# A change to a kernel

A Trainium2 kernel in raw Bass. Each change is traced through the code before it is run; then its result is given, and at the end why.

## The inputs

From the reference program:

~~~python
D_MODEL = 1024
BATCH = 1
SEQ = 512
DEPTH = 2
D_CONV = D_MODEL
CONV_WIDTH = 3
RET_HEADS = 4
RET_QK_DIM = 128
RET_V_DIM = 256
RET_QK = RET_HEADS * RET_QK_DIM
RET_V = RET_HEADS * RET_V_DIM
CHUNK = 128
ROPE_BASE = 10000.0
D_FF = 4 * D_MODEL
EPS = 1e-6
MAX_START = 1024
IN_SIZES = (D_CONV, D_CONV, D_CONV, RET_QK, RET_QK, RET_V, RET_V, D_MODEL, D_MODEL)
D_IN = 3 * D_CONV + 2 * RET_QK + 2 * RET_V + 2 * D_MODEL
DEPTH_2 = 1
GRID_W = 64
CTX_LEN = 256
N_MIXERS = 2
N_MOD = 6
NORM_EPS = 1e-6
NA_HEADS = 16
NA_HEAD_DIM = D_MODEL // NA_HEADS
NA_WIN_H = 8
NA_WIN_W = 16
HY_FILTER_WIDTH = 64
HY_EMB_DIM = 33
HY_BANDS = (HY_EMB_DIM - 1) // 2
HY_SHORT_WIDTH = 3
HY_DECAY_TARGET = 1e-2
HY_SHORT_DECAY_PCT = 0.3
HY_LONG_DECAY_PCT = 1.5
D_FF_2 = 2816
FFN_CONV_WIDTH = 3
_drawn_inputs = setup_inputs
def setup_inputs(seed=0):
    out = dict(first_inputs(seed))
    for name, value in second_inputs(seed + 1).items():
        if name != "x":
            out[name + "_2"] = value
    return out
def setup_inputs(seed=0):
    import zlib
    import numpy as np
    out = dict(_drawn_inputs(seed))
    spreads = {}
    factors = {'ret_norm': 6.576,
     'norm_final': 2.727,
     'l0_norm1_2': 7.842,
     'l0_na_q_gain_2': 8.0,
     'l0_na_k_gain_2': 8.0,
     'l0_na_rpb_2': 8.0,
     'l0_ffn_conv_b_2': 31.567,
     'l0_norm2_2': 8.0}
    for name, (base, spread) in spreads.items():
        noise = np.random.default_rng([zlib.crc32(name.encode()), seed]).standard_normal(out[name].shape)
        drawn = base * np.exp(spread * noise) if base else spread * noise
        out[name] = __import__('jax').numpy.asarray(drawn.astype(out[name].dtype))
    for name, factor in factors.items():
        out[name] = (out[name] * factor).astype(out[name].dtype)
    return out
~~~

## The kernel

This version passes the check below. Parts that the changes do not touch are left out, as marked.

~~~python
from contextlib import ExitStack
import numpy as np
import concourse.bass as bass
from concourse import mybir
F32 = mybir.dt.float32
F32R = mybir.dt.float32r
I32 = mybir.dt.int32
ACT = mybir.ActivationFunctionType
ALU = mybir.AluOpType
AX_X = mybir.AxisListType.X
P = 128
D = 1024
DT = D // P
S = 512
# ... lines 15 to 19 left out
RH, RQK, RV = 4, 128, 256
TOK = S // P
# ... lines 22 to 26 left out
QK_JOBS = 2 * RH
V_JOBS = RH * RV // P
G_JOBS = RH * RV // P
# ... lines 30 to 56 left out
MOD_TILES = 6 * DT
# ... lines 58 to 64 left out
CTX = 256
GRID_W, GRID_H = 64, S // 64
# ... lines 67 to 69 left out
TILES = NH // 2
STEPS = TOK
KEYS = 256
# ... lines 73 to 76 left out
MASKS = sum(REAL_KEYS)
# ... lines 78 to 85 left out
V_STARTS = [0, 64, 192, 320, 384]
# ... lines 87 to 121 left out
PARAMS = -(-(PAR_COND + 2 * DT) // 8) * 8
# ... lines 123 to 129 left out
def build(nc, x, ctx_in, weights, mod_weights, params, positions, decay, key_mask, rpb, block_ones, ident, out):
    ROUNDS = weights.shape[0] // RING
    X_PARTS, X_PART = DT // 2, 2
    LATE = 2
    ctx = ExitStack()
    with ctx:
        sem = lambda name: ctx.enter_context(nc.semaphore(name))
        KB = 1024
        base = -(-nc.sbuf_base // 64) * 64
        def at(name, offset, shape, dt=F32):
            return nc.alloc_sbuf_tensor_at(name, [P, *shape], dt, offset=base + offset)
# ... lines 141 to 143 left out
        X = at("X", 0, [DT, S])
        H_hi, H_lo, Hf, Hlf = pair("H", 16 * KB)
        A_hi, A_lo, Af, Alf = pair("A", 48 * KB)
# ... lines 147 to 151 left out
        decay_sb = at("decay_sb", 192 * KB, [RH, S])
        rope = at("rope", 200 * KB, [2, S])
        par = at("par", 204 * KB, [PARAMS])
        ones = at("ones", 204 * KB + 4 * PARAMS, [P])
        mod = at("mod", 204 * KB + 4 * PARAMS + 512, [2 * MOD_TILES])
        cond = at("cond", 204 * KB + 4 * PARAMS + 512 + 8 * MOD_TILES, [DT, 2])
        eps = at("eps", 204 * KB + 4 * PARAMS + 512 + 8 * MOD_TILES + 64, [1])
# ... lines 159 to 162 left out
        token_rstd = at("token_rstd", 211 * KB, [2 * TOK])
        early = at("early", 212 * KB, [2 * EARLY_G, S])
        root_of = lambda h: Alf[:, RH + h, :]
# ... lines 166 to 172 left out
        E = at("E", 104 * KB, [4, S])
        ROOT, SUMSQ = 2, 3
# ... lines 175 to 179 left out
        V_hi = at("V_hi", 80 * KB, [TOK, RH * RV], F32R)
        V_lo = at("V_lo", 96 * KB, [TOK, RH * RV], F32R)
# ... lines 182 to 196 left out
        k_lo_f = at("k_lo_f", 110 * KB, [2 * HEAD_KEYS + S - CTX])
        v_sb = at("v_sb", 116 * KB, [2, 7, P])
        prob = at("prob", 123 * KB, [2, S])
        pt = at("pt", 127 * KB, [2, 4, 2, P])
        toeplitz = at("toeplitz", 135 * KB, [2, REACH])
        mask_sb = at("mask_sb", 137 * KB, [MASKS])
        block_sb = at("block_sb", 137 * KB + 4 * MASKS, [P])
        ident_sb = at("ident_sb", 221 * KB, [P])
        sq_q = at("sq_q", 137 * KB + 4 * (MASKS + 2 * P), [S])
# ... lines 206 to 211 stand in the diff
        ctx_sum = at("ctx_sum", 218 * KB, [CTX])
        ctx_root = at("ctx_root", 219 * KB, [CTX])
        gated = at("gated", 192 * KB, [2, S + 2])
        conv = at("conv", 197 * KB, [2, S])
        gains = at("gains", 204 * KB + 4 * PARAMS + 512 + 8 * MOD_TILES + 128, [3 * DT + 8])
        stat = at("stat", 204 * KB + 4 * PARAMS + 512 + 8 * MOD_TILES + 256, [12])
        MIN, SUM, INV, IDLE = 0, 2, 4, 6
        CTX_BANK, SUM_BANK, SCORE_BANKS, TURN_BANK, OUT_BANK = 2, 3, (4, 5), 6, 7
# ... lines 220 to 226 stand in the diff
        w_loaded = [sem(f"w_loaded{q}") for q in range(RING)]
        w_hi_ready = sem("w_hi_ready")
        w_lo_ready = sem("w_lo_ready")
        jobs_done = sem("jobs_done")
        bank_free = sem("bank_free")
        tiles_ready = sem("tiles_ready")
        ev_ready = sem("ev_ready")
        ss_ready = sem("ss_ready")
        ms_ready = sem("ms_ready")
# ... lines 236 to 242 left out
        var_ready = sem("var_ready")
        squares_added = sem("squares_added")
# ... lines 245 to 248 left out
        dev_ready = sem("dev_ready")
# ... lines 250 to 282 left out
        late_loaded = sem("late_loaded")
# ... lines 284 to 287 left out
        hc_scaled = sem("hc_scaled")
        hc_high = sem("hc_high")
        hc_ready = sem("hc_ready")
        ctx_mm = sem("ctx_mm")
        sq_ready = {kind: sem(f"sq_{kind}_ready") for kind in ("kc", "k", "q")}
        raw_copied = {kind: sem(f"raw_{kind}_copied") for kind in ("kc", "k", "q")}
        sum_ready = {kind: sem(f"sum_{kind}_ready") for kind in ("kc", "k", "q")}
        root_ready = {kind: sem(f"root_{kind}_ready") for kind in ("kc", "k", "q")}
        item_ready = {kind: sem(f"item_{kind}_ready") for kind in ("kc", "k", "q")}
        vt_ready = sem("vt_ready")
# ... lines 298 to 303 stand in the diff
        exp_ready = sem("exp_ready")
        inv_ready = sem("inv_ready")
        prob_ready = sem("prob_ready")
        turned = sem("turned")
        pt_ready = sem("pt_ready")
        weighed = sem("weighed")
        o_split = sem("o_split")
        conv_ready = sem("conv_ready")
        out_stored = sem("out_stored")
        by_group = mod[:, :].rearrange("p (g s w) -> p g s w", s=MOD_GROUP, w=2)
# ... lines 314 to 335 left out
        def qk_place(job):
            return (job % 2) * RH + job // 2
        def v_columns(tile):
            return slice(tile // TOK * V_WIDE, (tile // TOK + 1) * V_WIDE)
# ... lines 340 to 347 left out
        def head_bias(head, kind):
            o = (head % BIAS_SLOTS) * BIAS_LEN + kind * KEYS
            own = bias[:, o:o + KEYS]
# ... lines 351 to 389 left out
        def _(pool):
            def low(n, q, hi=None, lo=None, first=False):
# ... lines 392 to 394 left out
                for c in range(V_WIDE if first else 0, BLK, LOW_COLS):
                    last = nc.gpsimd.tensor_tensor(lo[:, c:c + LOW_COLS], w_raw[:, q, c:c + LOW_COLS],
                                                   hi[:, c:c + LOW_COLS].bitcast(F32), ALU.subtract)
                last.then_inc(w_lo_ready, 1)
            def low_rounds(first, last):
                with pool.Fori(first, last) as i:
                    for q in range(RING):
                        low(i * RING + q, q)
            for n in range(RING):
                low(n, n, first=n < 2)
            for L in range(DEPTH):
                core = L * LAYER_JOBS + JOB_G + EARLY_G + RING - 1
                low_rounds(L * LAYER_JOBS // RING + (L == 0), core // RING)
                for n in range(core // RING * RING, core):
# ... lines 409 to 416 stand in the diff
            def head_biases(head):
                if head < 2:
                    pool.wait_ge(bias_cleared, 1)
                pool.wait_ge(toep_loaded[head % 2], (head // 2 + 1) * 16)
                if head >= BIAS_SLOTS:
                    T, a = divmod(head - BIAS_SLOTS, 2)
                    pool.wait_ge(min_ready, 2 * STEPS * T + 2 * (STEPS - 1) + a + 1)
                for kind in range(3):
                    n = REAL_KEYS[kind]
                    o = (head % BIAS_SLOTS) * BIAS_LEN + kind * KEYS + REAL[kind].start
                    t = TOEPLITZ_OFF[kind]
                    last = nc.gpsimd.tensor_tensor(
                        bias[:, o:o + n], mask_sb[:, MASK_OFF[kind]:MASK_OFF[kind] + n],
                        toeplitz[:, head % 2, t:t + n], ALU.subtract)
                last.then_inc(bias_ready, 1)
# ... lines 432 to 444 stand in the diff
            for q in range(2, RING):
                low(WO_JOB + RING + q, q)
            low_rounds(WO_ROUND + 2, ROUNDS)
        @block.tensor
        def _(pe):
            def product(dst, w, xs, start, stop):
                for a, (l, r) in enumerate(((0, 0), (0, 1), (1, 0))):
                    mm = nc.tensor.matmul(dst, w[l], xs[r], start=start and a == 0, stop=stop and a == 2)
                return mm
# ... lines 454 to 466 left out
            def norm_sum(v, by_token=False):
                pe.wait_ge(ss_ready, v + 1)
                if by_token:
                    if v:
                        pe.wait_ge(mod_reduced, v // 2 * FF_GROUPS)
                    for t in range(TOK):
                        nc.tensor.matmul(ps[:, TOKEN_BANK, 2 * t:2 * t + 2], E[:, SUMSQ, t * P:(t + 1) * P],
                                         ones[:, 0:2], start=True, stop=True)
                nc.tensor.matmul(ps[:, NORM_BANK, :], ones[:, :], E[:, SUMSQ, :], start=True,
                                 stop=True).then_inc(ms_ready, 1)
            def value_jobs(L, n0, tiles):
                pe.wait_ge(bank_free, n0 + RING)
                for i in range(V_JOBS // RING):
# ... lines 480 to 483 left out
                    for q in range(RING):
# ... lines 485 to 491 left out
                        for kk in range(V_TILES):
# ... lines 493 to 496 left out
                            for t in range(TOK):
                                mm = product(ps[:, i * TOK + t, :],
# ... lines 499 to 502 left out
            def attention(L, n):
                def g_job(m):
                    job(n + JOB_G + m, m % RING, H_hi, H_lo, L * LAYER_TILES + TILE_H,
                        bank=EARLY_BANKS[m] if m < EARLY_G else None)
                def scores(u):
                    h, j = divmod(u, TOK)
# ... lines 509 to 513 left out
                    product(ps[:, RET_BANKS[u % 3], 0:S - j * P], (A_hi[:, RH + h, k_tile], A_lo[:, RH + h, k_tile]),
                            (A_hi[:, h, j * P:S], A_lo[:, h, j * P:S]), True, True).then_inc(sc_ready, 1)
                def values(u):
                    h, j = divmod(u, TOK)
                    pe.wait_ge(st_ready, L * 16 + (u + 1))
                    if u == TOK:
                        pe.wait_ge(bank_free, n + JOB_G + EARLY_G + RING)
                    if j == 0 and h >= 2:
                        pe.wait_ge(o_copied, L * RH + (h - 1))
                    cols = S - j * P
                    for t in range(2):
                        v = slice((2 * h + t) * P, (2 * h + t + 1) * P)
                        mm = product(ps[:, O_BANKS[h % 2] + t, j * P:S], (V_hi[:, j, v], V_lo[:, j, v]),
# ... lines 527 to 536 stand in the diff
                scores(0)
                scores(1)
                g_job(1)
                for u in range(units):
# ... lines 541 to 553 stand in the diff
            pe.sem_inc(bank_free, RING)
            pe.sem_inc(mod_used, 1)
            for L in range(DEPTH):
                n = L * LAYER_JOBS
                tiles = L * LAYER_TILES
                value_jobs(L, n + JOB_V, tiles + TILE_H)
                jobs(n + JOB_QK, QK_JOBS, H_hi, H_lo, tiles + TILE_H)
                attention(L, n)
                jobs(n + JOB_CONV, CONV_JOBS, H_hi, H_lo, tiles + TILE_H)
                with pe.Fori(0, PAIR_JOBS // RING) as i:
# ... lines 564 to 575 left out
                for g in range(FF_GROUPS):
# ... lines 577 to 583 left out
                    elif L == DEPTH - 1 and g == FF_GROUPS - 1:
                        for m in range(DT):
                            job(ng + m, m % RING, H_hi, H_lo, tiles + TILE_H2)
                            if m == 3:
                                pe.wait_ge(ctx_ss_ready, 1)
                                nc.tensor.matmul(ps[:, NORM_BANK, 0:CTX], ones[:, :], ctx_sum[:, :], start=True,
# ... lines 590 to 600 left out
                    for s, src in enumerate(summed):
                        mm = nc.tensor.transpose(ps[:, MOD_BANK + s // TOK, s % TOK * P:(s % TOK + 1) * P], src,
# ... lines 603 to 607 left out
            def dense(T, kind, first, last):
                n = job_of(T, kind)
                if first == 0:
                    pe.wait_ge(w_lo_ready, n + 1)
                    if kind == "k" and T:
                        pe.wait_ge(sq_ready["q"], T)
                    if kind == "q" and T:
                        pe.wait_ge(vt_ready, 2 * T)
                    if kind == "v":
                        pe.wait_ge(sq_ready["k"], T + 1)
                for k in range(first, last):
                    if T == 0 and kind == "k":
                        pe.wait_ge(tiles_ready, ATT_TILE + (k + 1))
                    mm = product(ps[:, n % 2, :], weight_tiles(n, k), (H_hi[:, k, :], H_lo[:, k, :]),
                                 k == 0, k == DT - 1)
                if last == DT:
                    mm.then_inc(jobs_done, 1)
            def dense_ctx(T, kind):
                n = job_of(T, kind)
                pe.wait_ge(w_lo_ready, n + 1)
                if kind == "k":
                    pe.wait_ge(sq_ready["kc"], T)
# ... lines 630 to 633 left out
                elif T:
                    pe.wait_ge(root_ready["kc"], T + 1)
                dst = ctx_values(T) if kind == "v" else ps[:, CTX_BANK, 0:CTX]
                for k in range(DT):
                    if T == 0 and kind == "k":
                        pe.wait_ge(hc_ready, k + 1)
                    mm = product(dst, weight_tiles(n, k), (HC_hi[:, k, :], HC_lo[:, k, :]), k == 0, k == DT - 1)
                mm.then_inc(ctx_mm, 1)
            def head_sums(T, kind):
                pe.wait_ge(sq_ready[kind], T + 1)
                if kind == "kc":
                    dst, src = ctx_sums(T), sq_kc
                    pe.wait_ge(vt_ready, 2 * T)
                elif kind == "k":
                    dst, src = ps[:, SUM_BANK, :], sq_k
                    pe.wait_ge(v_ready, 2 * T)
                    if T == 0:
                        pe.wait_ge(root_ready["kc"], 1)
# ... lines 652 to 658 stand in the diff
                    pe.wait_ge(root_ready["q"], T + 1)
                else:
                    pe.wait_ge(v_ready, 2 * T + 1)
                for c, tile in enumerate(range(4) if part == 0 else range(4, 7)):
                    if tile < len(V_STARTS):
                        src = vt[:, V_STARTS[tile]:V_STARTS[tile] + P]
                    else:
                        src = vt_ctx[:, (tile - 5) * P:(tile - 4) * P]
                    mm = nc.tensor.transpose(ps[:, SUM_BANK, c * P:(c + 1) * P], src, ident_sb[:, :])
                mm.then_inc(v_mm, 1)
            def scores(g):
                T, i = divmod(g, STEPS)
                if i == 0:
                    for kind in ("k", "q", "kc"):
# ... lines 673 to 712 left out
            def output(m, first, last):
                if first == 0:
                    pe.wait_ge(w_lo_ready, WO_JOB + m + 1)
                    if m == 0:
                        pe.wait_ge(sq_ready["q"], TILES)
# ... lines 718 to 755 left out
            def split_sum(v, last, count):
                pe.wait_ge(ss_ready, v + 1)
                nc.tensor.matmul(ps[:, NORM_BANK, :], ones[:, :], E[:, SUMSQ, :], start=True, stop=False)
                pe.wait_ge(last, count)
                nc.tensor.matmul(ps[:, NORM_BANK, :], ones[:, :], E[:, 0, :], start=False,
# ... lines 761 to 766 left out
            nc.tensor.matmul(ps[:, TOKEN_BANK, :], ones[:, :], early[:, SUM1, :], start=True,
                             stop=True).then_inc(ms1_ready, 1)
            pe.wait_ge(late_loaded, 16 * LATE)
            dense_ctx(0, "v")
            head_sums(0, "kc")
            dense_ctx(1, "k")
            for k in range(DT):
                dense(0, "k", k, k + 1)
                dense(0, "q", k, k + 1)
            head_sums(0, "k")
            dense(0, "v", 0, DT)
            head_sums(0, "q")
            dense(1, "k", 0, DT)
            turn_values(0, 0)
            dense(1, "q", 0, 2)
            turn_values(0, 1)
            scores(0)
            dense(1, "q", 2, 3)
            head_sums(1, "kc")
            head_sums(1, "k")
            dense(1, "q", 3, 5)
            for t in range(TILES):
                T, after = t + 1, t + 2
                for p in range(STEPS):
                    g = STEPS * t + p
                    turn(g, 0)
                    if T < TILES:
                        if p == 0:
                            dense(T, "q", 5, 7)
                        if p == 1:
                            dense(T, "v", 3, 5)
                    if after < TILES:
                        if p == 2:
                            dense(after, "k", 2, 4)
                        if p == 3:
                            dense(after, "q", 0, 2)
# ... lines 803 to 813 left out
                    if t == TILES - 1 and p == 3:
                        output_ahead(0, 2)
                    turn(g, 1)
                    if g + 1 < TILES * STEPS:
                        scores(g + 1)
                    if t == TILES - 1 and p == 3:
                        output_ahead(2, 3)
                    if p % 2:
                        weigh(t, p // 2)
                    if T < TILES:
# ... lines 824 to 831 stand in the diff
                            turn_values(T, 0)
                    if after < TILES:
                        if p == 1:
                            dense(after, "k", 0, 2)
                        if p == 2:
                            dense_ctx(after, "k")
                            dense(after, "k", 4, 6)
                            turn_values(T, 1)
# ... lines 840 to 847 stand in the diff
                    if t == TILES - 2 and p == 3:
                        output(1, 4, 6)
                    if t == TILES - 1 and p == 0:
                        output(2, 2, 6)
                    if t == TILES - 1 and p == 1:
                        output(3, 2, 4)
                    if t == TILES - 1 and p == 2:
                        for m in range(WO_AHEAD):
                            output(m, 6, 7)
# ... lines 857 to 884 left out
        def _(act):
# ... lines 886 to 904 left out
            def evacuate(r, q, func, dst):
                act.wait_ge(jobs_done, r * RING + (q + 1 + RING))
                nc.scalar.activation(dst, ps[:, q, :], func).then_inc(ev_ready, 1)
            def gate(r, s, src, dst):
                act.wait_ge(bank_free, r * RING + (s + 1 + RING))
                nc.scalar.activation(dst, src, ACT.Sigmoid).then_inc(ev_ready, 1)
            def gates(dst):
                def epilogue(r, i, s):
                    if s % 2 == 0:
                        gate(r, s, dst[:, s, :], dst[:, s, :])
                return epilogue
            def root(v, dst, by_token=False):
                act.wait_ge(ms_ready, v + 1)
                if by_token:
                    nc.scalar.activation(token_rstd[:, :], ps[:, TOKEN_BANK, 0:2 * TOK], ACT.Sqrt, bias=eps[:, :],
                                         scale=1.0 / D)
                nc.scalar.activation(dst, ps[:, NORM_BANK, :], ACT.Sqrt, bias=eps[:, :],
# ... lines 922 to 925 left out
            def final_parts(n, m):
                act.wait_ge(bank_free, n + m + RING + 1)
                nc.scalar.activation(E[:, SQUARES[m % 2] if m else SUMSQ, :], X[:, m, :], ACT.Square,
                                     scale=weigh_roots[:, m:m + 1]).then_inc(sq_done, 1)
                nc.scalar.activation(early[:, SQUARES1[m % 2] if m else SUM1, :], X[:, m, :], ACT.Square).then_inc(sq1_done, 1)
                nc.scalar.activation(in_columns(Hlf[:, m, :]), by_column(X[:, m, :]), ACT.Copy,
                                     scale=both_gains[:, m:m + 1]).then_inc(u_ready, 1)
            def stream_parts(n, m, base, L):
                act.wait_ge(bank_free, n + m + RING + 1)
                stream_high(m, base, L)
                nc.scalar.activation(E[:, SQUARES[m % 2] if m else SUMSQ, :], X[:, m, :], ACT.Square).then_inc(sq_done, 1)
# ... lines 937 to 944 left out
            def ctx_high(m):
                act.wait_ge(hc_scaled, m + 1)
                nc.scalar.activation(HC_hi[:, m, :], HC_lo_f[:, m, :], ACT.Identity,
                                     bias=vector(SH1, m, 1)).then_inc(hc_high, 1)
            def high_parts(v, shift, between=None):
                for m in range(DT):
                    act.wait_ge(h_scaled, v * DT + (m + 1))
                    nc.scalar.activation(H_hi[:, m, :], Hlf[:, m, :], ACT.Identity,
                                         bias=vector(shift, m)).then_inc(h_high, 1)
# ... lines 954 to 962 left out
            for j in range(X_PARTS):
# ... lines 964 to 971 left out
                if j:
                    part = slice((j - 1) * X_PART, j * X_PART)
                    nc.scalar.activation(Af[:, part, :], X[:, part, :], ACT.Square).then_inc(x_squared, 1)
            part = slice((X_PARTS - 1) * X_PART, DT)
            nc.scalar.activation(Af[:, part, :], X[:, part, :], ACT.Square).then_inc(x_squared, 1)
# ... lines 977 to 979 left out
            for L in range(DEPTH):
# ... lines 981 to 986 left out
                def value_high(tile):
                    act.wait_ge(v_centered, L * V_JOBS + tile + 1)
                    nc.scalar.activation(V_hi[:, tile % TOK, v_columns(tile)], centered(tile),
                                         ACT.Copy).then_inc(v_high, 1)
                def turned_high(job):
                    act.wait_ge(qk_turned, L * QK_JOBS + job + 1)
                    nc.scalar.activation(A_hi[:, qk_place(job), :], Alf[:, qk_place(job), :],
# ... lines 994 to 1008 left out
                    nc.scalar.activation(kept, kept, ACT.Silu).then_inc(ev_ready, 1)
                for m in range(EARLY_G):
                    ahead(r + JOB_G // RING, m)
                for m in range(EARLY_G):
                    g_gate(m)
                for h in range(RH):
                    act.wait_ge(pv_done, L * (RH * TOK) + TOK * (h + 1))
                    for t in range(2):
                        nc.scalar.activation(Clf[:, 2 * h + t, :], ps[:, O_BANKS[h % 2] + t, :], ACT.Copy)
# ... lines 1018 to 1024 stand in the diff
                    g_gate(m)
                phase(r + JOB_CONV // RING, CONV_JOBS // RING)
                phase(r + JOB_RET // RING, PAIR_JOBS // RING, gates(Af))
                phase(r + JOB_MIX // RING, PAIR_JOBS // RING, gates(Cf))
                for m in range(O_JOBS):
                    ahead(r + (JOB_O + m) // RING, m % RING)
                    stream_parts(L * LAYER_JOBS + JOB_O, m, PAR_NORM2, L)
                for g in range(FF_GROUPS):
                    rg = r + (JOB_FF + g * FF_GROUP_JOBS) // RING
# ... lines 1034 to 1038 left out
                    elif L == DEPTH - 1 and g == FF_GROUPS - 1:
                        act.wait_ge(both_ready, 1)
                        nc.scalar.activation(weigh_roots[:, :], both_gains[:, DT:2 * DT], ACT.Sqrt).then_inc(weights_ready, 1)
                        act.wait_ge(jobs_done, ATT_JOB - FF_GROUP_JOBS + RING)
                        act.dma_start(ctx_sb[:, :, :], ctx_in).then_inc(ctx_loaded, 16)
                        for m in range(DT):
                            ahead(rg + m // RING, m % RING)
                            if m == 0:
                                act.wait_ge(ctx_loaded, 16)
                                nc.scalar.activation(ctx_sq[:, :, :], ctx_sb[:, :, :], ACT.Square).then_inc(ctx_squared, 1)
                            if m == 3:
                                act.wait_ge(ctx_ms_ready, 1)
                                nc.scalar.activation(ctx_root[:, :], ps[:, NORM_BANK, 0:CTX], ACT.Sqrt, bias=eps[:, :],
# ... lines 1052 to 1069 left out
            act.dma_start(mask_sb[:, :], key_mask).then_inc(late_loaded, 16)
            act.dma_start(block_sb[:, :], block_ones).then_inc(late_loaded, 16)
            for side in range(2):
                act.dma_start(toeplitz[:, side, :], rpb[side]).then_inc(toep_loaded[side], 16)
            squared = {"kc": sq_kc, "k": sq_k, "q": sq_q}
            def projected(T, kind):
                if kind == "kc":
                    return ps[:, CTX_BANK, 0:CTX], k_lo_f[:, (T % 2) * HEAD_KEYS + S:(T % 2 + 1) * HEAD_KEYS]
                if kind == "k":
                    return ps[:, job_of(T, kind) % 2, :], k_lo_f[:, (T % 2) * HEAD_KEYS:(T % 2) * HEAD_KEYS + S]
                return ps[:, job_of(T, kind) % 2, :], q_lo_f[:, T % 2, :]
            def squares(T, kind):
                src, raw = projected(T, kind)
                if kind == "kc":
                    act.wait_ge(ctx_mm, 2 * T + 1)
                else:
                    act.wait_ge(jobs_done, job_of(T, kind) + RING + 1)
# ... lines 1087 to 1093 stand in the diff
                nc.scalar.activation(squared[kind][:, :], src, ACT.Sqrt, bias=eps[:, :],
                                     scale=1.0 / HD).then_inc(root_ready[kind], 1)
            def exponential(g, head):
                act.wait_ge(min_ready, 2 * g + head + 1)
                nc.scalar.activation(prob[:, head, :], prob[:, head, :], ACT.Exp,
                                     bias=stat[:, MIN + head:MIN + head + 1], scale=-1.0,
                                     accum_out=stat[:, SUM + head:SUM + head + 1]).then_inc(exp_ready, 1)
            def divide(g, head):
                act.wait_ge(inv_ready, 2 * g + head + 1)
# ... lines 1103 to 1112 left out
            nc.scalar.activation(in_columns(rstd_sq[:, :]), by_column(ps[:, NORM_BANK, :]), ACT.Sqrt, bias=eps_sq[:, :],
                                 scale=1.0 / D).then_inc(rt_ready, 1)
            ahead_at(ATT_JOB + 3)
            squares(0, "kc")
            act.wait_ge(ms1_ready, 1)
            nc.scalar.activation(rstd[:, :], ps[:, TOKEN_BANK, :], ACT.Sqrt, bias=eps[:, :],
                                 scale=1.0 / D).then_inc(rt1_ready, 1)
            head_roots(0, "kc")
# ... lines 1121 to 1123 left out
            head_roots(0, "k")
            act.wait_ge(ctx_mm, 2)
            head_roots(0, "q")
# ... lines 1127 to 1129 left out
            squares(1, "kc")
# ... lines 1131 to 1133 left out
                divide(0, head)
            head_roots(1, "kc")
            head_roots(1, "k")
            for t in range(TILES):
                T, after = t + 1, t + 2
                for p in range(STEPS):
                    g = STEPS * t + p
                    copy_turned(g, 0)
                    if p == 3 and after < TILES:
# ... lines 1143 to 1148 stand in the diff
                        ahead_at(job_of(after, "k"))
                    if g + 1 < TILES * STEPS:
                        for head in range(2):
                            exponential(g + 1, head)
                        if p == 0 and T < TILES:
# ... lines 1154 to 1160 stand in the diff
                        head_roots(after, "k")
                    if T < TILES and p == 1:
                        ahead_at(job_of(after, "k") + 1)
                    if T < TILES and p == 2:
                        ahead_at(job_of(after, "k") + 2)
                    if t == TILES - 2 and p == 3:
                        ahead_at(WO_JOB + 3)
                    if t == TILES - 1 and p == 1:
                        act.wait_ge(w_loaded[0], (WO_ROUND + 2) * 16)
# ... lines 1170 to 1173 left out
            def wo_parts_high(m):
                act.wait_ge(bank_free, WO_JOB + m + RING + 1)
                nc.scalar.activation(E[:, SQUARES[m % 2] if m else SUMSQ, :], X[:, m, :],
                                     ACT.Square).then_inc(wo_squared, 1)
# ... lines 1178 to 1188 left out
            for g, kt in enumerate(FF2_GROUPS):
                def gate(r, i, s):
# ... lines 1191 to 1193 left out
                    if isinstance(r, int) and r == FF2_ROUND and t == 0:
                        act.wait_ge(scaled_up, 1)
                        nc.scalar.activation(gated[:, 0, 1:S + 1], E[:, 0, :], ACT.Identity,
                                             bias=up_shift[:, 0:1]).then_inc(ev_ready, 1)
# ... lines 1198 to 1202 left out
                    nc.scalar.activation(conv[:, t, :], conv[:, t, :], ACT.Gelu,
                                         bias=par[:, bass.ds(m + PAR_CB2, 1)]).then_inc(ev_ready, 1)
# ... lines 1205 to 1220 left out
        def _(dve):
            fence = dve.drain
            V = nc.vector
            def split(whole, hi, lo, ready=tiles_ready):
# ... lines 1225 to 1227 left out
                V.tensor_tensor(lo, whole, hi.bitcast(F32), ALU.subtract).then_inc(ready, 1)
# ... lines 1229 to 1232 left out
            def sum_squares(m):
                fence()
                square = V.tensor_tensor(E[:, 0 if m else SUMSQ, :], X[:, m, :], X[:, m, :], ALU.mult)
                if m == 0 or m == DT - 1:
                    return square
                fence()
                return V.tensor_tensor(E[:, SUMSQ, :], E[:, SUMSQ, :], E[:, 0, :], ALU.add)
            def stream_low(v, m, gain):
                dve.wait_ge(h_high, v * DT + (m + 1))
                V.scalar_tensor_tensor(out=H_lo[:, m, :], in0=X[:, m, :], scalar=gain(m), in1=H_hi[:, m, :].bitcast(F32),
                                       op0=ALU.mult, op1=ALU.subtract).then_inc(tiles_ready, 1)
# ... lines 1244 to 1255 left out
            def finish_last(m):
# ... lines 1257 to 1262 left out
                if m:
                    last = V.tensor_tensor(early[:, SUM1, :], early[:, SUM1, :], early[:, SQUARES1[m % 2], :], ALU.add)
                if m == DT - 1:
                    last.then_inc(ss1_ready, 1)
            def invert_root(v, by_token=False):
                dve.wait_ge(rt_ready, v + 1)
                if by_token:
                    V.reciprocal(token_rstd[:, :], token_rstd[:, :])
                V.reciprocal(rstd[:, :], rstd[:, :])
                fence()
                if by_token:
                    V.tensor_tensor(rstd_sq[:, :], rstd[:, :], rstd[:, :], ALU.mult)
# ... lines 1275 to 1280 stand in the diff
                    return V.tensor_copy(E[:, SUMSQ, :], Hf[:, 0, :])
                return V.tensor_tensor(E[:, SUMSQ, :], E[:, SUMSQ, :], Hf[:, m, :], ALU.add)
            def angles():
                V.tensor_copy(Cf[:, 0, :], z_pos[:, :])
                fence()
                V.tensor_scalar(Cf[:, 0, :], Cf[:, 0, :], par[:, PAR_FREQ:PAR_FREQ + 1], None, ALU.mult)
            def full_turns(shift):
                fence()
                V.tensor_scalar(Cf[:, 1, :], Cf[:, 0, :], INV_2PI, shift, ALU.mult, ALU.add)
# ... lines 1290 to 1311 left out
            pair_sum = lambda dst, a, b: V.tensor_tensor(Af[:, dst:dst + 2, :], Af[:, a:a + 2, :], Af[:, b:b + 2, :], ALU.add)
            first_gain = lambda m: column(PAR_NORM1 + m, 0)
            def first_low_half(q):
                dve.wait_ge(first_split, q + 1)
                V.tensor_tensor(w_lo[:, q, 0:V_WIDE], w_raw[:, q, 0:V_WIDE], w_hi[:, q, 0:V_WIDE].bitcast(F32),
                                ALU.subtract).then_inc(first_low, 1)
# ... lines 1318 to 1347 left out
            for L in range(DEPTH):
# ... lines 1349 to 1358 left out
                def value_low(tile):
                    dve.wait_ge(v_high, L * V_JOBS + tile + 1)
                    V.tensor_tensor(V_lo[:, tile % TOK, v_columns(tile)], centered(tile),
                                    V_hi[:, tile % TOK, v_columns(tile)].bitcast(F32),
                                    ALU.subtract).then_inc(tiles_ready, 1)
                for tile in range(V_JOBS):
                    if tile % TOK == 0:
                        job_done(r + (JOB_V // RING + tile // TOK), RING - 1)
                    bank = ps[:, tile, :].rearrange("p (h v) -> p h v", v=RV)
                    t = tile % TOK
# ... lines 1369 to 1378 left out
                    if tile < TOK:
                        fence()
                        dve.sem_inc(bank_free, 2)
                    if tile == TOK - 1:
# ... lines 1383 to 1388 left out
                def gate_in(r, q, dst):
                    job_done(r, q)
                    V.tensor_tensor(dst, ps[:, q, :], rstd[:, :], ALU.mult).then_inc(bank_free, 1)
                def turned_low(job):
                    m = qk_place(job)
                    dve.wait_ge(qk_high, L * QK_JOBS + job + 1)
                    V.tensor_tensor(A_lo[:, m, :], Alf[:, m, :], A_hi[:, m, :].bitcast(F32),
                                    ALU.subtract).then_inc(tiles_ready, 1)
                for job in range(QK_JOBS):
# ... lines 1398 to 1406 left out
                    V.tensor_tensor(Alf[:, qk_place(job), :], Cf[:, 0, :], Cf[:, 1, :], ALU.add).then_inc(qk_turned, 1)
# ... lines 1408 to 1414 left out
                def decayed(u):
                    h, j = divmod(u, TOK)
                    n = S - j * P
                    dve.wait_ge(sc_ready, L * (RH * TOK) + (u + 1))
                    if u >= 3:
                        dve.wait_ge(pv_done, L * (RH * TOK) + (u - 2))
                    V.tensor_tensor(st_tmp[:, u % 2, 0:n], ps[:, RET_BANKS[u % 3], 0:n], decay_sb[:, h, 0:n], ALU.mult)
                    split(st_tmp[:, u % 2, 0:n], ST[:, u % 3, 0, 0:n], ST[:, u % 3, 1, 0:n], st_ready)
                def head_inverse(h):
                    dve.wait_ge(dev_ready, L * RH + (h + 1))
                    V.reciprocal(root_of(h), root_of(h))
                    fence()
                def gated_head(m):
                    V.scalar_tensor_tensor(out=Bf[:, 6, :], in0=Clf[:, m, :], scalar=column(PAR_RET + m, L),
                                           in1=root_of(m // 2), op0=ALU.mult, op1=ALU.mult)
# ... lines 1430 to 1432 left out
                    if m == 0:
                        dve.wait_ge(pv_done, (L + 1) * (RH * TOK))
# ... lines 1435 to 1439 left out
                for u in range(2, RH * TOK):
# ... lines 1441 to 1476 left out
                with dve.Fori(0, PAIR_JOBS // RING) as i:
                    for q in range(0, RING, 2):
# ... lines 1479 to 1481 left out
                        V.tensor_tensor(Alf[:, i * 2 + q // 2, :], Af[:, q, :], ps[:, q + 1, :],
                                        ALU.mult).then_inc(bank_free, 1)
                with dve.Fori(0, PAIR_JOBS // RING) as i:
                    for q in range(0, RING, 2):
# ... lines 1486 to 1491 left out
                        V.tensor_tensor(Alf[:, m, :], Cf[:, 4, :], Alf[:, m, :], ALU.add)
                        split(Alf[:, m, :], A_hi[:, m, :], A_lo[:, m, :])
# ... lines 1494 to 1505 left out
                def ctx_low(m):
                    dve.wait_ge(hc_high, m + 1)
                    V.scalar_tensor_tensor(out=HC_lo[:, m, :], in0=HC_lo_f[:, m, :], scalar=vector(SH1, m, 1),
                                           in1=HC_hi[:, m, :].bitcast(F32), op0=ALU.add,
                                           op1=ALU.subtract).then_inc(hc_ready, 1)
# ... lines 1511 to 1568 left out
                for g in range(FF_GROUPS):
                    rg = r + (JOB_FF + g * FF_GROUP_JOBS) // RING
                    ff_up(rg, *((A_hi, A_lo, Alf) if g % 2 == 0 else (C_hi, C_lo, Clf)),
# ... lines 1572 to 1594 left out
                else:
# ... lines 1596 to 1599 left out
                    V.tensor_tensor(by_step[:, :, :, 1], all_of(SH2), by_step[:, :, :, 0].bitcast(F32),
                                    ALU.subtract).then_inc(shift_split, 1)
# ... lines 1602 to 1614 left out
            def shifted_low(m, count, shift):
                dve.wait_ge(h_high, (DEPTH * 2 + (shift == SH2)) * DT + count + 1)
                V.scalar_tensor_tensor(out=H_lo[:, m, :], in0=Hlf[:, m, :], scalar=vector(shift, m),
                                       in1=H_hi[:, m, :].bitcast(F32), op0=ALU.add,
                                       op1=ALU.subtract).then_inc(tiles_ready, 1)
# ... lines 1620 to 1638 left out
            V.memset(bias[:, BIAS_SLOTS * BIAS_LEN:], 0.0)
            for slot in range(BIAS_SLOTS):
                V.memset(bias[:, slot * BIAS_LEN + REAL[0].stop:slot * BIAS_LEN + KEYS], MASKED)
                V.memset(bias[:, slot * BIAS_LEN + 2 * KEYS:slot * BIAS_LEN + 2 * KEYS + REAL[2].start], MASKED)
            dve.drain()
            dve.sem_inc(bias_cleared, 1)
            first_stream()
            def item_parts(T, kind):
                if kind == "q":
                    return [x[:, T % 2, :] for x in (q_lo_f, q_hi, q_lo)]
                first = (T % 2) * HEAD_KEYS + (S if kind == "kc" else 0)
                return [x[:, first:first + (CTX if kind == "kc" else S)] for x in (k_lo_f, k_hi, k_lo)]
            def item_scaled(T, kind):
                root, gain = {"kc": (sq_kc, par[:, PAR_KG:PAR_KG + 1]), "k": (sq_k, par[:, PAR_KG:PAR_KG + 1]),
                              "q": (sq_q, gains[:, 3 * DT:3 * DT + 1])}[kind]
# ... lines 1654 to 1682 left out
                V.tensor_copy(vt_ctx[:, :], ctx_values(T)).then_inc(vt_ready, 1)
            def values_turned(T, part):
                first, count = 4 * part, 4 - part
                dve.wait_ge(v_mm, 2 * T + part + 1)
                V.tensor_copy(v_sb[:, T % 2, first:first + count, :].rearrange("p a v -> p (a v)"),
                              ps[:, SUM_BANK, 0:count * P]).then_inc(v_ready, 1)
            def output(T):
                dve.wait_ge(weighed, 2 * T + 2)
                V.tensor_copy(B_hi[:, T, :], ps[:, OUT_BANK, :])
# ... lines 1692 to 1697 stand in the diff
            item_split(0, "k")
            values_out(0)
            item_scaled(0, "q")
            item_split(0, "q")
            values_turned(0, 0)
            values_turned(0, 1)
            least(0)
            inverses(0)
            for t in range(TILES):
                T = t + 1
                for p in range(STEPS):
                    g = STEPS * t + p
                    if T < TILES:
                        if p == 0:
                            item_scaled(T, "kc")
                            item_split(T, "kc")
# ... lines 1714 to 1733 left out
            def wo_part(m):
                fence()
                dve.wait_ge(wo_high, m + 1)
                V.scalar_tensor_tensor(out=C_lo[:, m, :], in0=X[:, m, :], scalar=gains[:, 2 * DT + m:2 * DT + m + 1],
                                       in1=C_hi[:, m, :].bitcast(F32), op0=ALU.mult,
                                       op1=ALU.subtract).then_inc(wo_parts, 1)
                dve.wait_ge(wo_squared, m + 1)
                if 0 < m < DT - 1:
                    last = V.tensor_tensor(E[:, SUMSQ, :], E[:, SUMSQ, :], E[:, SQUARES[m % 2], :], ALU.add)
# ... lines 1743 to 1766 left out
            for g, kt in enumerate(FF2_GROUPS):
                hi, lo, lo_f = ((A_hi, A_lo, Alf), (B_hi, B_lo, Blf))[g % 2]
# ... lines 1769 to 1810 left out
def hybrid_stream(w_in, w_conv_out, w_ret_out, w_o, w_up, w_down):
    t = tiles_of(w_in)
    conv_b, conv_c, conv_u = t[0:DT], t[DT:2 * DT], t[2 * DT:3 * DT]
    at = 3 * DT
    qk = t[at:at + QK_JOBS].reshape(2, RH, P, D).transpose(1, 0, 2, 3).reshape(QK_JOBS, P, D)
# ... lines 1816 to 1825 left out
def decay_table():
    log_gamma = np.log1p(-np.exp2(-5.0 - np.arange(RH)))
# ... lines 1828 to 1846 left out
def key_masks():
    masks = []
    for tile, kind in ((0, 0), (1, 1), (3, 2)):
        qc = tile * (P // GRID_H) + np.arange(P) // GRID_H
        kc = (KEY0[tile] + np.arange(KEYS)) // GRID_H
        first = np.clip(qc - WIN // 2, 0, GRID_W - WIN)[:, None]
        masks.append(np.where((kc >= first) & (kc < first + WIN), 0.0, MASKED)[:, REAL[kind]])
# ... lines 1854 to 1905 left out
~~~

## The check

Each version is built for the chip and then run in the instruction-level simulator with its race detector on. The run must end, and the outputs must be finite and agree with the reference within bounds. A version can fail by a data race, a semaphore race, a deadlock, NaN or inf, wrong values, a read of memory that it has not written, or a refusal by the build. The simulator fills memory that was never written with NaN and refuses most reads of bytes that still belong to an earlier tile.

## Change 1, to the kernel above

~~~diff
--- before.py
+++ after.py
@@ -206,6 +206,13 @@
         sq_kc = at("sq_kc", 139 * KB + 4 * (MASKS + 2 * P), [CTX])
         sq_k = at("sq_k", 78 * KB, [S])
         vt = at("vt", 94 * KB, [S])
+        square_hi = {"k": at("k_square_hi", 212 * KB, [S], F32R), "q": at("q_square_hi", 216 * KB, [S], F32R)}
+        square_lo = {"k": at("k_square_lo", 214 * KB, [S], F32R), "q": at("q_square_lo", 218 * KB, [S], F32R)}
+        block_r = at("block_r", 220 * KB + 512, [P], F32R)
+        ones_r = at("ones_r", 221 * KB + 512, [P], F32R)
+        spread_hi = at("spread_hi", 216 * KB, [S], F32R)
+        spread_lo = at("spread_lo", 218 * KB, [S], F32R)
+        FIRST_SPLIT = {"kc": TILES, "k": 2, "q": 3}
         bias = at("bias", 192 * KB, [BIAS_SLOTS * BIAS_LEN + CTX])
         vt_ctx = at("vt_ctx", 203 * KB, [CTX])
         ctx_sq = at("ctx_sq", 72 * KB, [DT, CTX])
@@ -220,7 +227,7 @@
         ps = ctx.enter_context(nc.psum_tensor("ps", [P, 8, 512], F32))
         NORM_BANK, MOD_BANK, TOKEN_BANK = 4, 5, 6
         mod_turns = ps[:, MOD_BANK:MOD_BANK + 3, :].rearrange("p b (s n) -> p (b s) n", n=P)
-        RET_BANKS, VAR_BANK = (4, 5, 1), 0
+        RET_BANKS, VAR_BANKS = (4, 5, 1), (0, 0, 0, 4)
         O_BANKS = (2, 6)
         WO_BANK, SHIFT_BANK = 5, 6
         EARLY_BANKS = (0, 6)
@@ -298,6 +305,9 @@
         v_mm = sem("v_mm")
         v_ready = sem("v_ready")
         bias_cleared = sem("bias_cleared")
+        square_low = {kind: sem(f"square_{kind}_low") for kind in ("k", "q")}
+        block_copied = sem("block_copied")
+        ones_copied = sem("ones_copied")
         bias_ready = sem("bias_ready")
         s_ready = sem("s_ready")
         min_ready = sem("min_ready")
@@ -409,8 +419,14 @@
                     low(n, n % RING)
                 for h in range(RH):
                     pool.wait_ge(o_copied, L * RH + (h + 1))
-                    nc.gpsimd.tensor_tensor(Alf[:, h, :], Alf[:, h, :], Alf[:, RH + h, :],
-                                            ALU.add).then_inc(squares_added, 1)
+                    nc.gpsimd.tensor_tensor(Alf[:, h, :], Alf[:, h, :], Alf[:, RH + h, :], ALU.add)
+                    if h:
+                        pool.wait_ge(var_ready, L * RH + h)
+                    pool.drain()
+                    nc.gpsimd.tensor_copy(spread_hi[:, :], Alf[:, h, :])
+                    pool.drain()
+                    nc.gpsimd.tensor_tensor(spread_lo[:, :], Alf[:, h, :], spread_hi[:, :].bitcast(F32),
+                                            ALU.subtract).then_inc(squares_added, 1)
                 for n in range(core, core // RING * RING + RING):
                     low(n, n % RING)
                 low_rounds(core // RING + 1, (L + 1) * LAYER_JOBS // RING)
@@ -432,13 +448,21 @@
             for n in range(ATT_JOB, ATT_JOB + 3):
                 low(n, n % RING)
             pool.wait_ge(late_loaded, 16 * LATE)
+            def low_square(T, kind):
+                pool.wait_ge(sq_ready[kind], T + 1)
+                nc.gpsimd.tensor_tensor(square_lo[kind][:, :], {"k": sq_k, "q": sq_q}[kind][:, :],
+                                        square_hi[kind][:, :].bitcast(F32), ALU.subtract).then_inc(square_low[kind], 1)
             for T in range(TILES):
                 n = ATT_JOB + 3 * T + 3
+                if T >= FIRST_SPLIT["q"]:
+                    low_square(T, "q")
                 low(n, n % RING)
                 head_biases(2 * T)
                 low(n + 1, (n + 1) % RING)
                 head_biases(2 * T + 1)
                 low(n + 2, (n + 2) % RING)
+                if FIRST_SPLIT["k"] <= T + 1 < TILES:
+                    low_square(T + 1, "k")
             low(WO_JOB + 3, 3)
             low(WO_JOB + WO_AHEAD, 0, wo_hi[:, :], wo_lo[:, :])
             low(WO_JOB + WO_AHEAD + 1, 1, w5_hi[:, :], w5_lo[:, :])
@@ -527,10 +551,13 @@
                                      (ST[:, u % 3, 0, 0:cols], ST[:, u % 3, 1, 0:cols]), j == 0, j == TOK - 1)
                     mm.then_inc(pv_done, 1)
                 def variance(h):
+                    if h == 0 and L == 0:
+                        pe.wait_ge(ones_copied, 1)
                     pe.wait_ge(squares_added, L * RH + (h + 1))
                     if h:
                         pe.wait_ge(dev_ready, L * RH + h)
-                    nc.tensor.matmul(ps[:, VAR_BANK, :], ones[:, :], Alf[:, h, :], start=True,
+                    nc.tensor.matmul(ps[:, VAR_BANKS[h], :], ones_r[:, :], spread_hi[:, :], start=True, stop=False)
+                    nc.tensor.matmul(ps[:, VAR_BANKS[h], :], ones_r[:, :], spread_lo[:, :], start=False,
                                      stop=True).then_inc(var_ready, 1)
                 units = RH * TOK
                 g_job(0)
@@ -541,13 +568,12 @@
                     if u + 2 < units:
                         scores(u + 2)
                     values(u)
-                    if u % TOK == 2 and u > TOK:
+                    if u % TOK == 3 and u > TOK:
                         variance(u // TOK - 1)
                 pe.wait_ge(o_copied, L * RH + (RH - 1))
                 g_job(2)
+                g_job(3)
                 variance(RH - 1)
-                g_job(3)
-                pe.wait_ge(dev_ready, L * RH + RH)
                 for m in range(4, G_JOBS):
                     g_job(m)
             pe.sem_inc(jobs_done, RING)
@@ -652,7 +678,14 @@
                 else:
                     dst, src = ps[:, SUM_BANK, :], sq_q
                     pe.wait_ge(root_ready["k"], T + 1)
-                nc.tensor.matmul(dst, block_sb[:, :], src[:, :], start=True, stop=True).then_inc(sum_ready[kind], 1)
+                if T < FIRST_SPLIT[kind]:
+                    nc.tensor.matmul(dst, block_sb[:, :], src[:, :], start=True, stop=True).then_inc(sum_ready[kind], 1)
+                else:
+                    pe.wait_ge(block_copied, 1)
+                    nc.tensor.matmul(dst, block_r[:, :], square_hi[kind][:, :], start=True, stop=False)
+                    pe.wait_ge(square_low[kind], T - FIRST_SPLIT[kind] + 1)
+                    nc.tensor.matmul(dst, block_r[:, :], square_lo[kind][:, :], start=False,
+                                     stop=True).then_inc(sum_ready[kind], 1)
             def turn_values(T, part):
                 if part == 0:
                     pe.wait_ge(vt_ready, 2 * T + 2)
@@ -824,8 +857,11 @@
                         if p == 0:
                             dense(T, "q", 7, DT)
                             dense_ctx(T, "v")
-                            head_sums(T, "q")
+                            if T < FIRST_SPLIT["q"]:
+                                head_sums(T, "q")
                             dense(T, "v", 0, 3)
+                            if T >= FIRST_SPLIT["q"]:
+                                head_sums(T, "q")
                         if p == 1:
                             dense(T, "v", 5, DT)
                         if p == 2:
@@ -840,8 +876,8 @@
                             dense(after, "k", 6, DT)
                         if p == 3:
                             head_sums(after, "kc")
+                            dense(after, "q", 2, 5)
                             head_sums(after, "k")
-                            dense(after, "q", 2, 5)
                     if t == TILES - 2 and p == 2:
                         output(0, 2, 6)
                         output(1, 0, 3)
@@ -1018,7 +1054,7 @@
                         sq = nc.scalar.activation(Alf[:, h + RH * t, :], ps[:, O_BANKS[h % 2] + t, :], ACT.Square)
                     sq.then_inc(o_copied, 1)
                     act.wait_ge(var_ready, L * RH + (h + 1))
-                    nc.scalar.activation(root_of(h), ps[:, VAR_BANK, :], ACT.Sqrt, bias=eps[:, :],
+                    nc.scalar.activation(root_of(h), ps[:, VAR_BANKS[h], :], ACT.Sqrt, bias=eps[:, :],
                                          scale=1.0 / RV).then_inc(dev_ready, 1)
                 for m in range(EARLY_G, G_JOBS):
                     ahead(r + (JOB_G + m) // RING, m % RING)
@@ -1087,7 +1123,10 @@
                 if T:
                     act.wait_ge(item_ready[kind], T)
                 nc.scalar.activation(raw, src, ACT.Copy).then_inc(raw_copied[kind], 1)
-                nc.scalar.activation(squared[kind][:, :], src, ACT.Square).then_inc(sq_ready[kind], 1)
+                square = nc.scalar.activation(squared[kind][:, :], src, ACT.Square)
+                if T >= FIRST_SPLIT[kind]:
+                    square = nc.scalar.activation(square_hi[kind][:, :], src, ACT.Square)
+                square.then_inc(sq_ready[kind], 1)
             def head_roots(T, kind):
                 act.wait_ge(sum_ready[kind], T + 1)
                 src = ctx_sums(T) if kind == "kc" else ps[:, SUM_BANK, :]
@@ -1143,6 +1182,8 @@
                         squares(after, "kc")
                         squares(after, "k")
                     copy_turned(g, 1)
+                    if p == 1 and FIRST_SPLIT["q"] <= T < TILES:
+                        head_roots(T, "q")
                     if p == 1 and T < TILES:
                         if t == 0:
                             act.wait_ge(ctx_mm, 2)
@@ -1154,7 +1195,7 @@
                             squares(T, "q")
                         for head in range(2):
                             divide(g + 1, head)
-                    if p == 0 and T < TILES:
+                    if p == 0 and T < FIRST_SPLIT["q"]:
                         head_roots(T, "q")
                     if p == 3 and after < TILES:
                         head_roots(after, "kc")
@@ -1275,6 +1316,8 @@
             V.memset(ones[:, :], 1.0)
             V.memset(eps[:, :], EPS)
             V.memset(eps_sq[:, :], EPS * EPS)
+            fence()
+            V.tensor_copy(ones_r[:, :], ones[:, :]).then_inc(ones_copied, 1)
             def add_square(m):
                 fence()
                 if m == 0:
@@ -1692,6 +1735,8 @@
                 fence()
                 V.tensor_tensor(A_lo[:, T, :], ps[:, OUT_BANK, :], B_hi[:, T, :].bitcast(F32),
                                 ALU.subtract).then_inc(o_split, 1)
+            dve.wait_ge(late_loaded, 16 * LATE)
+            V.tensor_copy(block_r[:, :], block_sb[:, :]).then_inc(block_copied, 1)
             item_scaled(0, "kc")
             item_split(0, "kc")
             item_scaled(0, "k")
~~~

### Trace

1. Hunks in order.
 - Placement: `square_hi/lo` for k at 212 to 216 KB, for q at 216 to 220 KB; `spread_hi/lo` at 216 to 220 KB; `block_r` at 220.5 KB; `ones_r` at 221.5 KB; `FIRST_SPLIT` is kc 8, k 2, q 3 if TILES is 8.
 - `VAR_BANKS` is (0, 0, 0, 4).
 - New semaphores: `square_low`, `block_copied`, `ones_copied`.
 - Pool splits the retention squares and, in attention, the q and k squares.
 - PE: `variance` becomes two F32R matmuls, at u % 4 == 3; `g_job(3)` moves before `variance(3)`; the wait on `dev_ready` for RH goes.
 - PE: `head_sums` gains a split form; q sums and k sums are issued later.
 - ACT: `squares` writes a second square; q roots move to p == 1 for T >= 3.
 - DVE copies `ones_r` and `block_r`.

2. Is memory reused while live? `ident_sb` spans 221 to 221.5 KB, so `block_r` ends where it starts and `ones_r` starts where it ends. The new top is 222 KB plus `base`, against 221.5 KB before. The Trainium skill's SBUF page gives 224 KiB active. The value of `base` is not printed; the growth is 512 bytes, and `base` has to fit in the about 2 KB between 222 and 224 KB.

3. `early` starts at 212 KB. `EARLY_BANKS` has two entries, so with EARLY_G 2 it has four 2 KB slots and its upper two coincide with `spread_hi/lo`. Are those upper slots live during retention? The printed uses are `SUM1` and `SQUARES1`, in `final_parts`, in `finish_last` and in PE's `ms1_ready` matmul, all from the last feed-forward group on. The assignments to `kept` and the slot numbers are left out. No printed access places a retention value at slots 2 or 3. `ctx_sum` and `ctx_root` are used in the last feed-forward group and in the context normalisation, before the first attention split.

4. Pool in retention, h = 0: it waits `o_copied` for 1, adds, drains, copies to `spread_hi`, drains, subtracts into `spread_lo`, then increments `squares_added`. The partitions match across these instructions, and each dependent one follows a drain. For h = 1 the wait `var_ready >= L * RH + h` is 1, so the first pair of matmuls has read both halves before they are overwritten. Layer 1, h = 0 has no `var_ready` wait. It does wait `o_copied` for 5, which ACT raises only after waiting `var_ready` for 4. That closes it.

5. Can the later variance lock PE? The calls are now at u = 7, 11, 15, then after the loop. Head 0: ACT raises `o_copied` to 1 after `pv_done` 4, and Pool can finish; PE reaches variance(0) after values(7). ACT then sets `dev_ready` 1 and handles head 1. values(8) needs `o_copied` 1, and values(12) needs 2, which follows `var_ready` 1 and `pv_done` 8. variance(1) at u = 11 needs `squares_added` 2 and `dev_ready` 1. variance(2) at u = 15 needs `pv_done` 12 through `o_copied` 3. variance(3) needs `pv_done` 16. All precede their consumers on PE.

6. DVE is the other party: `head_inverse(h)` waits `dev_ready`, and `decayed(7)` must not follow a wait for variance(0). Its calls lie in left-out lines. The printed `gated_head` part waits for the full `pv_done` of the layer at m == 0, behind its read of the root and ahead of its split; `head_inverse` waits only for `dev_ready`. Nothing printed gives a cycle.

7. Bank 4 for variance(3): its last score is u = 15, since 15 % 3 = 0. `decayed(15)` reads it before `split` increments `st_ready`, and values(15) waits for that count. Bank 0 holds variances 0 to 2. The removed wait protected g_job(4), which writes bank 0. variance(3) now waits `dev_ready` for L * RH + 3 before that job, so ACT has read variance(2). g_job(3) uses bank 3, the second O bank of head 2; `o_copied` 3 precedes it. Its low weights belong to `n < core`, and core is JOB_G + 5, so Pool made them before the squares loop. The next NORM_BANK write follows the retention outputs that consume the last root.

8. F32R constants. `ones` is set, `fence()` drains, then `ones_r` is copied and counted; PE waits once, before the first variance. `block_r` follows `late_loaded` 32 on DVE, and PE waits `block_copied`. Both matmul operands are F32R, and the low half is added with start=False. The constants are exact and the squares carry two pieces, so a precision loss is not indicated.

9. Attention counts. k: Pool runs T + 1 = 2 to 7, six increments; `head_sums(2, "k")` waits 1 and T = 7 waits 6. q: T = 3 to 7, five increments; T = 3 waits 1 and T = 7 waits 5. `sq_ready` is raised by the second square, also once per T. ACT and Pool both touch `sq_k`: the root overwrites it after `sum_ready`, whose matmul waits `square_low`. The next `square_hi` follows the previous `head_roots`, hence the previous matmuls; `square_lo` follows that `square_hi` through `sq_ready`.

10. Can Pool block weights that PE needs first? Iteration T = 3 starts with `low_square(3, "q")`, satisfied by ACT at t = 2, p = 0 after dense(3, "q"). It then makes the k weights of tile 4, used by dense(4, "k", 0, 2) at t = 2, p = 1. The v weights of tile 3, needed by dense(3, "v", 0, 3) before the q sum, came in iteration 2. `low_square(4, "k")` ends iteration 3; ACT squares tile 4 at t = 2, p = 3 and PE needs the result in the same step. The intervening biases depend at most on earlier tiles' minima if the slots number three (11 KB before `vt_ctx`), and the v weights are made high at p = 2. T = 7 follows the same pattern, with output weights next; `output(0, ...)` itself waits for `sq_ready["q"]` 8.

11. Does the root delayed to p == 1 close a loop? For T = 3, t = 2, ACT at p = 0 divides g = 9 after DVE's inverse; at p = 1 it copies both turns of g = 9, then takes the q root. Those turns need ACT's prob and PE. The printed DVE part at p = 0 shows only `kc`; where `item_scaled(T, "q")` sits is left out. In the old order the root came after divide(9), so DVE must already give inverses(9) before waiting for it. `turn_values(3, 0)`, the next SUM_BANK writer, is at p = 2 and waits `root_ready["q"]` 4. Moving dense(after, "q", 2, 5) changes no first-part wait.

12. Weighing: no fault follows from the printed lines. The riskiest new access is `spread_hi` rewritten by Pool while PE may read it; `pool.wait_ge(var_ready, L * RH + h)` closes it, with `o_copied` across layers. What remains is the unseen `early` slots and DVE ordering. The forecast is that the version passes.

Verdict before the run: it passes the check (chance of passing: 76 in 100).

### Result

The version passed the check. It also gave the right result on a Trainium2 chip.

## Why change 1 passed

A near version deadlocked:

~~~text
DeadlockException: Deadlock detected!
simulate(): machine quiescent with 21 timeline(s) still parked — deadlock:
  core 0 I-11539: parked on SemWait { wait: SyncWait { sync_type: semaphore, id: 179, ant_name: Some("sum_k_ready"), wait_mode: sem_ge_imm, wait_value: Some(3), wait_reg: None }, receive_overhead_ns: 8 }
  core 0 I-15393: parked on SemWait { wait: SyncWait { sync_type: semaphore, id: 196, ant_name: Some("s_ready"), wait_mode: sem_ge_imm, wait_value: Some(11), wait_reg: None }, receive_overhead_ns: 7 }
[cut]
~~~

From that version to this one:

~~~diff
--- before.py
+++ after.py
@@ -684,5 +684,5 @@
                     pe.wait_ge(block_copied, 1)
                     nc.tensor.matmul(dst, block_r[:, :], square_hi[kind][:, :], start=True, stop=False)
-                    pe.wait_ge(square_low[kind], T + 1)
+                    pe.wait_ge(square_low[kind], T - FIRST_SPLIT[kind] + 1)
                     nc.tensor.matmul(dst, block_r[:, :], square_lo[kind][:, :], start=False,
                                      stop=True).then_inc(sum_ready[kind], 1)
~~~

The new place most likely to break is the `square_low` wait in `head_sums`, because Pool does not start counting at tile 0. `FIRST_SPLIT` gives 2 for k, and `if FIRST_SPLIT["k"] <= T + 1 < TILES` makes Pool's first `low_square` that of tile 2, so it leaves the semaphore at 1. `T - FIRST_SPLIT[kind] + 1` asks for exactly 1 at tile 2 and 6 at tile 7. For q, the same line asks for 1 at tile 3 and 5 at tile 7.

The near version asked for `T + 1`, which is 3 at tile 2. Pool could not supply it: its second k increment waits `sq_ready["k"]` for 4, the square of tile 3, and that follows a projection that PE issues after the blocked matmul. PE therefore never issues the matmul that raises `sum_k_ready`. ACT's `head_roots(2, "k")` waits `sum_ready[kind], T + 1`, which is the message's `sum_k_ready` at 3. The park on `s_ready` at 11 is likely downstream of the same stall.

The rule comes from the code: where a semaphore is raised only once a trip and the wait is for that same trip's increment, as with `square_low`, the wait's value must equal the increments its producer has made by that trip, counted from the producer's first trip.

The trace in hindsight. The forecast was right. Step 9 decided it: it counted six k increments and five q increments and matched the wait at both ends, 1 and 6 for k, 1 and 5 for q.

Step 3 rested on left-out lines for the upper slots of `early`, step 6 on left-out `head_inverse` calls, step 11 on the unprinted place of `item_scaled(T, "q")`, and step 10 on a guess of three bias slots. The pass settles these for the simulator run: no deadlock and no race was reported. Step 2's `base`, whose value is not printed, also fitted, since the build accepted the kernel. The chip run gave the right result too.

To carry over. When a change adds a semaphore that only later loop trips raise, count its increments from the first trip that raises it, and compare that with the wait at the first and last consuming trip.
